# A change to a kernel

A Trainium2 kernel in raw Bass. Each change is traced through the code before it is run; then its result is given, and at the end why.

## The inputs

From the reference program:

~~~python
D_MODEL = 1024
BATCH = 1
SEQ = 512
DEPTH = 2
GRID_W = 64
NA_HEADS = 8
NA_HEAD_DIM = 64
NA_WIN_ROWS = 8
NA_WIN_COLS = 16
NA_W = NA_HEADS * NA_HEAD_DIM
RET_HEADS = 4
RET_QK_DIM = 128
RET_V_DIM = 256
RET_CHUNK = 128
RET_QK_W = RET_HEADS * RET_QK_DIM
RET_V_W = RET_HEADS * RET_V_DIM
ROPE_BASE = 10000.0
IN_SIZES = (NA_W, NA_W, NA_W, RET_QK_W, RET_QK_W, RET_V_W, RET_V_W, D_MODEL, D_MODEL)
IN_SPLITS = tuple(int(s) for s in np.cumsum(IN_SIZES)[:-1])
D_IN = int(sum(IN_SIZES))
D_FF = 2816
CONV_W = 3
PLE_DIM = 256
LN_EPS = 1e-5
GN_EPS = 1e-6
DEEPNORM_ALPHA = (2.0 * DEPTH) ** 0.25
DEEPNORM_BETA = (8.0 * DEPTH) ** -0.25
DEPTH_2 = 1
D_MIX = D_MODEL
D_POOL = D_MIX // 2
D_SSM = D_MIX - D_POOL
POOL_WINDOWS = (2, 4, 8, 16)
N_POOL_GROUPS = len(POOL_WINDOWS)
POOL_GROUP = D_POOL // N_POOL_GROUPS
SSM_GROUP = 16
N_SSM_GROUPS = D_SSM // SSM_GROUP
SSM_STATE = 64
D_FF_2 = -(-8 * D_MODEL // (3 * 256)) * 256
RMS_EPS = 1e-6
DT_MIN = 1e-3
DT_MAX = 1e-1
def setup_inputs(seed=0):
    out = dict(first_inputs(seed))
    for name, value in second_inputs(seed + 1).items():
        if name != "x":
            out[name + "_2"] = value
    return out
def setup_inputs(seed=0):
    import zlib
    import numpy as np
    out = dict(_drawn_inputs(seed))
    spreads = {}
    factors = {'na_rpb': 48.0,
     'ret_decay_b': 21.408,
     'w_branch_a': 5.518,
     'conv_b': 8.0,
     'norm_mix_2': 6.115,
     'pool_scale_2': 6.814,
     'lam_re_2': 64.0,
     'lam_im_2': 42.6,
     'log_dt_2': 43.52,
     'b_re_2': 60.344,
     'b_im_2': 60.392,
     'c_re_2': 59.288,
     'c_im_2': 59.08,
     'b_glu_2': 200.0,
     'norm_ffn_2': 16.581,
     'norm_final_2': 22.443,
     'ret_decay_f': 23.848,
     'ln1_b': 8.0,
     'ln2_b': 8.0}
    for name, (base, spread) in spreads.items():
        noise = np.random.default_rng([zlib.crc32(name.encode()), seed]).standard_normal(out[name].shape)
        drawn = base * np.exp(spread * noise) if base else spread * noise
        out[name] = __import__('jax').numpy.asarray(drawn.astype(out[name].dtype))
    for name, factor in factors.items():
        out[name] = (out[name] * factor).astype(out[name].dtype)
    return out
~~~

## The kernel

This version passes the check below. Parts that the changes do not touch are left out, as marked.

~~~python
import concourse.bass as bass
from concourse import mybir
from contextlib import ExitStack
F32 = mybir.dt.float32
F32R = mybir.dt.float32r
ALU = mybir.AluOpType
ACT = mybir.ActivationFunctionType
P = 128
T = 512
D = 1024
KT = D // P
DEPTH = 2
GRID_W, ROWS, WIN_ROWS, WIN_COLS = 64, 8, 8, 16
# ... lines 14 to 16 left out
KEYS = 4 * HC * ROWS
# ... lines 18 to 21 left out
ALPHA = (2.0 * DEPTH) ** 0.25
LN_EPS, GN_EPS, RMS_EPS = 1e-5, 1e-6, 1e-6
# ... lines 24 to 44 left out
MIX = DEPTH
# ... lines 46 to 51 left out
N_UNITS = DEPTH * LAYER_U + MIX_U
# ... lines 53 to 60 left out
NORM_C, POOLS_C, SKIP_C, BGLU_C, HALF_C, QUART_C, INV_C = 0, 24, 28, 32, 36, 38, 42
MPAR = INV_C + SP_T * 16
# ... lines 63 to 73 left out
OUT_ORDER, OUT_EARLY = (0, 1, 6, 7, 2, 3, 4, 5), 6
# ... lines 75 to 80 left out
def build(nc, a, out):
    ctx = ExitStack()
    with ctx:
# ... lines 84 to 91 left out
        def sem(name):
            return ctx.enter_context(nc.semaphore(name))
# ... lines 94 to 103 left out
        pick = place("pick", [P, 4, P])
        ln_eps = place("ln_eps", [P, 1])
        warm = place("warm", [P, 1])
        gn_eps = place("gn_eps", [P, 1])
        lnp = place("lnp", [P, DEPTH, 4, KT])
        convp = place("convp", [P, DEPTH, 4, 2 * FT])
        decay = place("decay", [P, 2, DEPTH * RET_H])
        decay_a = place("decay_a", [P, 2 * DEPTH * RET_H])
        decay_b = place("decay_b", [P, 2 * DEPTH * RET_H])
# ... lines 113 to 137 left out
        bias = place("bias", [P, 2, KEYS], offset=z_at + 8192)
# ... lines 139 to 160 left out
        rstd = place("rstd", [P, T], offset=a_at + 16384)
# ... lines 162 to 167 left out
        rms_sb = place("rms_sb", [P, T], offset=z_sum_at)
# ... lines 169 to 173 left out
        mpar = place("mpar", [P, MPAR])
# ... lines 175 to 195 left out
        run = [place(f"run{i}", [P, T], offset=c_at + 8192 + 2048 * i) for i in range(2)]
# ... lines 197 to 217 left out
        out_t = place("out_t", [P, KT, T], offset=xh_at)
        rstd_3 = place("rstd_3", [P, T], offset=xh_at + KT * T * 4)
# ... lines 220 to 231 left out
        U_BANK, S_BANK, T_BANK, Y_BANK, O_BANK = bank[0:2], bank[2:4], bank[4:6], bank[6], bank[7]
# ... lines 233 to 235 left out
        C_BANK, R_BANK, SHIFT_BANK = S_BANK[0], S_BANK[0], S_BANK[1]
        LN_SQ, LN_SHIFT = U_BANK[0][:, 0:P], S_BANK[1][:, 0:P]
# ... lines 238 to 271 left out
        shift_sq, shift_kept, var_ready = sem("late_mean_squared"), sem("late_mean_kept"), sem("ln_variance")
# ... lines 273 to 275 left out
        rstd_spread = sem("rstd_spread")
        lstd, lrstd, normed = sem("ln_std"), sem("ln_rstd"), sem("ln_normed")
# ... lines 278 to 280 left out
        conv_mid, conv_left = sem("conv_centre"), sem("conv_left")
        gelu_done, glu_done = sem("gelu_done"), sem("glu_done")
        g_hi_s, g_lo_s = sem("g_hi_done"), sem("g_lo_done")
        out_done = sem("out_done")
        c_in, b_in, wb_in, wp_in = sem("ssm_c_in"), sem("ssm_b_states_in"), sem("ssm_b_in"), sem("w_pool_in")
        lam_in, log_dt_in = sem("eigenvalues_in"), sem("log_dt_in")
        mpar_in = sem("mixer_small_params_in")
        prep, lam_step, powers_ready, c_ready = sem("ssm_prep_step"), sem("ssm_eigenvalue_step"), sem("ssm_phase_powers"), sem("ssm_c_powers")
        phase_c, phase_s = sem("phase_cosines"), sem("phase_sines")
        wb_step, wb_ready, wb_apart = sem("ssm_b_step"), sem("ssm_b_powers"), sem("ssm_b_apart")
        kernel_done, kernel_ready = sem("ssm_kernel_done"), sem("ssm_kernel_ready")
        pool_step, pooled, pool_done = sem("pool_step"), sem("pooled"), sem("pool_product")
        pool_scaled = sem("pool_scaled")
        rms_copied = sem("rms_scale_copied")
        v_done, v_read = sem("ssm_block_inputs"), sem("ssm_block_inputs_read")
        turned, scanned, state_part = sem("ssm_turned"), sem("ssm_scanned"), sem("ssm_state_part")
        state_re, state_im = sem("ssm_state_re"), sem("ssm_state_im")
        y_done, y_skip, y_gelu = sem("ssm_y_done"), sem("ssm_y_skip"), sem("ssm_y_gelu")
        yg_hi_s, yg_lo_s, y_ssm = sem("yg_hi"), sem("yg_lo"), sem("y_ssm")
        mix_hi_s, mix_lo_s = sem("mix_hi"), sem("mix_lo")
        silu_done, hidden_done = sem("silu_done"), sem("hidden_done")
        gu_hi, gu_lo = sem("hidden_hi"), sem("hidden_lo")
        rms_set = sem("rms_eps_set")
        dve_passed = sem("dve_passed")
        block = ctx.enter_context(nc.Block())
        def stand(eng, passed):
# ... lines 307 to 327 left out
        def free_before(L, r, i=0):
            return L * (LAYER_R // 2) + i + r // 2 + 1
        def after_result(L, r, i=0):
            return bank_free[r % 2], free_before(L, r, i) + 1
        @block.sync
        def _(sp):
            def load(s, u):
                src = a["w"][u] if isinstance(u, int) else a["w"][bass.ds(u, 1)].rearrange("s p n -> p (s n)")
                sp.dma_start(stage[s][:, :, :].rearrange("p t n -> p (t n)"), src).then_inc(landed[s], 16)
            def load_x(i, first, end):
                sp.dma_start(z[:, first:end, :], a["x"][:, first:end, :]).then_inc(x_in[i], 16)
# ... lines 339 to 344 left out
            sp.dma_start(delta[:, :], a["delta"]).then_inc(delta_in, 16)
            load(3, 3)
            for dst, src in ((ident, "ident"), (pick, "pick")):
                sp.dma_start(dst[:], a[src]).then_inc(pe_params_in, 16)
            sp.dma_start(masks_raw[0][:, :, :], a["masks"]).then_inc(masks_in, 16)
            sp.dma_start(rope[:, :, :], a["rope"]).then_inc(cos_sin_in, 16)
            sp.dma_start(dt[:, 0, :], a["log_dt"]).then_inc(log_dt_in, 16)
            sp.dma_start(mpar[:, :], a["mpar"]).then_inc(mpar_in, 16)
            for dst, src in ((lnp, "lnp"), (convp, "convp")):
                sp.dma_start(dst[:], a[src]).then_inc(params_in, 16)
            def load_halves(s, u, half):
                src = a["w"][u:u + 2][:, :, half * 4 * P:(half + 1) * 4 * P].rearrange("s p n -> p s n")
                sp.dma_start(stage[s][:, :, :].rearrange("p (s k) n -> p s (k n)", s=2), src).then_inc(landed[s], 16)
            mix_u = DEPTH * LAYER_U
            with sp.Fori(1, (mix_u + GLU_U0) // RING) as n:
                for s in range(RING):
                    sp.wait_ge(lo_done, n * RING + (s - RING + 1))
                    load(s, n * RING + s)
            for u in range(GLU_U0, GU_U0 + 2):
                s = u % RING
                sp.wait_ge(lo_done, mix_u + u - RING + 1)
                if u < MS_U0:
                    load(s, mix_u + STREAM_GLU + u - GLU_U0)
                elif u < MP_U0:
                    load_halves(s, mix_u + STREAM_OUT + 2 * (u - MS_U0), 1)
                elif u < GU_U0:
                    load_halves(s, mix_u + STREAM_OUT + 2 * (u - MP_U0), 0)
                else:
                    load(s, mix_u + u)
            with sp.Fori((mix_u + GU_U0 + 2) // RING, N_UNITS // RING) as n:
                for s in range(RING):
                    sp.wait_ge(lo_done, n * RING + (s - RING + 1))
                    load(s, n * RING + s)
            for first, end in ((0, 2), (2, 4), (4, 6), (6, 7), (7, 8)):
                sp.wait_ge(normed, MIX * 2 * KT + end)
                sp.dma_start(out[:, first:end, :], out_t[:, first:end, :]).then_inc(out_done, 16)
            sp.wait_ge(out_done, 16 * 5)
        @block.gpsimd
        def _(pool):
            def low_part(n, s):
                pool.wait_ge(hi_done, n * RING + (s + 1))
                pool.tensor_tensor(w_lo[s][:, :, :], stage[s][:, :, :], w_hi[s][:, :, :].bitcast(F32),
                                   ALU.subtract).then_inc(lo_done, 1)
            tt, ts = pool.tensor_tensor, pool.tensor_scalar
            lows = [0]
            def next_low():
                low_part(lows[0] // RING, lows[0] % RING)
                lows[0] += 1
# ... lines 393 to 556 left out
            def low_parts(first, end):
                for u in range(first, end):
                    low_part(u // RING, u % RING)
            pool.wait_ge(lo_done, 2)
            low_parts(2, 12)
            step_sizes()
            low_parts(12, 32)
            def add_tile(total, tiles, k, summed, before, ready):
                pool.wait_ge(*ready)
                if k > 1:
                    pool.wait_ge(summed, before + (k - 1))
                pool.tensor_tensor(total[:, :], tiles(0) if k == 1 else total[:, :], tiles(k), ALU.add).then_inc(summed, 1)
            def x_low(n, k):
# ... lines 570 to 575 stand in the diff
                if L:
                    for s in range(RING - 1):
                        low_part(base, s)
                    for k in range(KT):
                        x_low(2 * L - 1, k)
                    low_part(base, RING - 1)
                with pool.Fori(base + (1 if L else 8), base + OUT0 // RING + 1) as n:
                    for s in range(RING):
                        low_part(n, s)
                if L:
                    pool.wait_ge(moments_done, 2 * L)
# ... lines 587 to 592 stand in the diff
                down_round = DOWN0 // RING + 1
                first_round = OUT0 // RING + 3
                if L == 0:
                    lows[0] = first_round * RING
                    next_low()
                    growth_and_angle()
                    next_low()
                    exp_rest(x, turns, exp2[:, :], next_low)
                    exp_series(mag, x, p, exp2[:, :], next_low)
                    quarter_turns()
# ... lines 603 to 611 left out
                    first_round = lows[0] // RING
                with pool.Fori(base + first_round, base + down_round) as n:
                    for s in range(RING):
                        low_part(n, s)
                pool.wait_ge(mean_done, 2 * L + 1)
                k = 1
                for u in range(down_round * RING, LAYER_U):
                    low_part(base + u // RING, u % RING)
                    if k < KT - 1 and (u == LAYER_U - 1 or DOWN0 + ((k + 1) * FT - 1) // UT + RING <= u):
                        add_tile(z_sum, z_tile, k, z_summed, L * LN_ADDS + OUT_EARLY - 1, after_result(L, DOWN_R0 + k))
# ... lines 622 to 627 stand in the diff
            def b_powers():
                pool.wait_ge(wb_in, 16)
                ar, ai = abar[:, 0, :, :], abar[:, 1, :, :]
                t0, t1 = (t[:, :, :] for t in t_b)
                for n, j in enumerate(range(BT - 2, -1, -1)):
                    br, bi, nr, ni = (w_b[:, i, c, :, :] for i in (j + 1, j) for c in (0, 1))
                    if n:
                        pool.wait_ge(wb_ready, 2 * n)
                    tt(nr, br, ar, ALU.mult).then_inc(wb_step, 1)
                    tt(t0, bi, ai, ALU.mult).then_inc(wb_step, 1)
# ... lines 638 to 643 left out
            def pooling(g):
# ... lines 645 to 660 left out
                tt(mean[:, 0:16], src[:, 0:16], mpar[:, INV_C + 16 * g:INV_C + 16 * g + 16], ALU.mult).then_inc(*pool_next())
# ... lines 662 to 684 left out
                mixer_low(u)
            with pool.Fori(mixer_round + 6, mixer_round + (MDOWN_U0 + 10) // RING) as n:
                for s in range(RING):
                    low_part(n, s)
            sq_tile = lambda k: sq_3[k % 4][:, :]
            k = 1
            for u in range(MDOWN_U0 + 10, MIX_U):
                if k < KT - 1 and MDOWN_U0 + ((k + 1) * FT - 1) // UT + RING < u:
                    add_tile(rstd_3, sq_tile, k, sq_summed, KT - 2, (squared, (MIX * 2 + 2) * KT + (k + 1)))
                    k += 1
                low_part(mixer_round + u // RING, u % RING)
            for k in range(k, KT - 1):
                add_tile(rstd_3, sq_tile, k, sq_summed, KT - 2, (squared, (MIX * 2 + 2) * KT + (k + 1)))
        @block.tensor
        def _(pe):
            def passes(dst, lhs, rhs, start, stop, swapped=False):
                for n, (i, j) in enumerate(((0, 0), (0, 1), (1, 0))):
                    mm = pe.matmul(dst, lhs[i], rhs[j], start=start and n == 0, stop=stop and n == 2)
                return mm
            def take_unit(L, u, i=0):
                pe.wait_ge(lo_done, L * LAYER_U + i + u + 1)
            def take_bank(L, r, i=0):
                pe.wait_ge(bank_free[r % 2], free_before(L, r, i))
                return U_BANK[r % 2]
            def wt(u, k):
                s = u % RING
# ... lines 711 to 759 left out
            def attention(L, t):
                it = L * 4 + t
                ui, ri = t * 12, t * 6
                def take_score(n):
# ... lines 764 to 767 left out
                    return S_BANK[n % 2]
# ... lines 769 to 885 left out
            def ln_moment(dst, tile, first=False, last=False):
                for i in range(4):
                    mm = pe.matmul(dst[32 * i:32 * i + 32, :], mean_w[:, 0:32], tile[:, i * P:(i + 1) * P], start=first, stop=last)
                return mm
            def ln_spread(dst, rows, ready, done):
                pe.wait_ge(*ready)
                for i in range(4):
                    mm = pe.matmul(dst[:, i * P:(i + 1) * P], pick[:, i, :], rows, start=True, stop=True)
                mm.then_inc(done, 1)
            def spread_shift(n):
                ln_spread(SHIFT_BANK, rstd[:, P:2 * P], (shift_kept, n + 1), shift_spread)
            def spread_scale(n):
                ln_spread(R_BANK, rstd[:, 0:P], (lrstd, n + 1), rstd_spread)
            def square_sum(tile, first, last):
                for i in range(4):
                    mm = pe.matmul(S_BANK[1][32 * i:32 * i + 32, 0:P], mean_w[:, 0:32], tile[:, i * P:(i + 1) * P], start=first, stop=last)
                return mm
            def mean_square(n, total, last):
                i = n - MIX * 2 - 1
                pe.wait_ge(sq_summed, i * (KT - 2) + (KT - 2))
                square_sum(total, True, False)
                pe.wait_ge(squared, n * KT + KT)
                square_sum(last, False, True).then_inc(square_mean, 1)
            def spread(n, rs):
                pe.wait_ge(lrstd, n + 1)
                for i in range(4):
                    mm = pe.matmul(S_BANK[0][:, i * P:(i + 1) * P], pick[:, i, :], rs[:, 0:P], start=True, stop=True)
                mm.then_inc(rstd_spread, 1)
            def square_term(n, k, squares):
                pe.wait_ge(squared, n * KT + (k + 1))
                mm = square_sum(squares[k % len(squares)], k == 0, k == KT - 1)
                if k == KT - 1:
                    mm.then_inc(square_mean, 1)
            def variance(n, squares):
                for k in range(KT):
                    square_term(n, k, squares)
            def out_proj(L):
                def merged_parts(k):
                    pe.wait_ge(merged_lo, L * 8 + (k + 1))
                    return merged_p[:, k, :], merged_p[:, 8 + k, :]
# ... lines 926 to 930 left out
                def squares_inside(k):
                    if k == 6:
                        pe.wait_ge(bank_free[0], free_before(L, PLE_R0))
                        for c in range(4):
                            pe.wait_ge(squared, n * KT + (c + 1))
                            ln_moment(LN_SQ, sq_out[squares[c]], first=c == 0)
# ... lines 937 to 947 left out
                ln_moment(LN_SHIFT, z[:, 6, :], first=True)
# ... lines 949 to 991 left out
            def down_layer(L):
# ... lines 993 to 997 left out
                if L == DEPTH - 1:
# ... lines 999 to 1003 left out
                ln_moment(LN_SQ, z_sum, first=True)
                pe.wait_ge(*after_result(L, DOWN_R0 + KT - 1))
                ln_moment(LN_SHIFT, z[:, 7, :], first=True, last=True).then_inc(shift_done, 1)
                pe.wait_ge(squared, n * KT + KT)
                ln_moment(LN_SQ, sq[0], last=True).then_inc(moments_done, 1)
                if L == DEPTH - 1:
                    conv_kernel(1)
                spread_shift(n)
                if L == DEPTH - 1:
                    conv_kernel(2)
                spread_scale(n)
                if L == DEPTH - 1:
                    conv_kernel(3)
            def mixer():
                n0 = MIX * 2
# ... lines 1019 to 1084 left out
                for k in range(KT + 1):
                    if k < KT:
                        pe.wait_ge(x_hi, n0 * KT + (k + 1))
                        for u in range(3):
                            high_passes(dst[u][:, :], wt(MIN_U0 + u, k), xm_parts(k), k == 0)
                    if k:
                        pe.wait_ge(x_lo, n0 * KT + k)
# ... lines 1092 to 1095 left out
                variance(n0, sq_1)
                spread(n0, rstd_1)
# ... lines 1098 to 1124 left out
                def second_norm(k):
                    if k == 6:
                        mean_square(n0 + 1, rstd_2, sq_2[(KT - 1) % 4])
                    if k == KT + 1:
                        spread(n0 + 1, rstd_2)
                first_units(MIX, GU_U0, GU_R0, (n0 + 1) * KT, inside=second_norm)
                for m in range(2, 4):
                    feature_unit(MIX, GU_U0 + m, GU_R0 + m, x_parts)
                with pe.Fori(1, FT // 2) as j:
                    for m in range(4):
                        feature_unit(MIX, GU_U0 + m, GU_R0 + m, x_parts, j * 4, j * 2)
                down(MIX, MDOWN_U0, MDOWN_R0, lambda k: (gu_lo, k + 1))
                mean_square(n0 + 2, rstd_3, sq_3[(KT - 1) % 4])
                spread(n0 + 2, rstd_3)
            pe.sem_inc(unit_used, 1)
            pe.wait_ge(consts_set, 4)
            for L in range(DEPTH):
                with pe.Fori(0, 4) as t:
                    attention(L, t)
                with pe.Fori(0, 2) as i:
                    branches(L, i)
                out_proj(L)
                ple(L)
                with pe.Fori(0, FT // 2) as j:
                    for m in range(4):
                        feature_unit(L, UP0 + m, UP_R0 + m, x_parts, j * 4, j * 2)
                down_layer(L)
            mixer()
        @block.scalar
        def _(act):
            copied = lambda dst, part: act.activation(dst, part, ACT.Copy)
            def round_ahead(L, u, i=0):
# ... lines 1157 to 1160 left out
                act.activation(w_hi[s][:, :, :], stage[s][:, :, :], ACT.Copy).then_inc(hi_done, 1)
            def unit_result(L, u, i=0):
                act.wait_ge(unit_used, L * LAYER_U + i + (u + 2))
            def attention(L, t):
                it = L * 4 + t
                ui = t * 12
                def copy_out(u, dst):
                    unit_result(L, u, ui)
                    act.activation(dst, U_BANK[u % 2][:, :], ACT.Copy).then_inc(rope_in, 1)
                def copy_blocks(u, dst, scale, blocks):
                    unit_result(L, u, ui)
                    return act.activation(dst.rearrange("p (b r c) -> p b r c", b=blocks.shape[1], r=ROWS), blocks, ACT.Copy, scale=scale)
                def ret_score_hi(m):
                    act.wait_ge(s_free[m % 2], it * 6 + (4 + m // 2 + 2))
                    act.activation(pr_hi[:, m, :], pr[m % 2][:, :], ACT.Copy).then_inc(pr_hi_s, 1)
                def exps(g):
                    act.wait_ge(nmax_ready, it * 2 + (g + 1))
                    for i in range(4 * g, 4 * g + 4):
                        s = s_t[:, i, key_cols(i // 2)]
                        act.activation(s, s, ACT.Exp, bias=row_nmax[:, i:i + 1], accum_out=row_sum[:, i:i + 1])\
                            .then_inc(exp_done, 1)
                def probs_t(i):
# ... lines 1183 to 1185 left out
                    act.activation(pt[:, i % 2, :], T_BANK[i % 2][:, 0:KEYS], ACT.Copy).then_inc(pt_ready, 1)
# ... lines 1187 to 1190 left out
                act.dma_start(bias_raw[:, :, :].rearrange("p h n -> p (h n)"),
                              a["bias"][bass.ds(it, 1)].rearrange("s p n -> p (s n)")).then_inc(bias_in, 16)
                copy_blocks(1, na_k[:, :], 1.0, key_view(U_BANK[1][:, :])).then_inc(na_hi, 1)
                round_ahead(L, 1, ui)
                act.activation(warm[:, :], ln_eps[:, :], ACT.Exp)
                round_ahead(L, 2, ui)
                act.wait_ge(bias_in, it * 16 + 16)
                in_key_order(copied, bias, bias_raw, bias_set)
# ... lines 1199 to 1206 left out
                act.activation(na_v[:, :, :].rearrange("p b n -> p (b n)"), O_BANK[:, :], ACT.Copy).then_inc(v_ready, 1)
# ... lines 1208 to 1218 left out
                for k, x in enumerate((r_q, r_k)):
                    act.wait_ge(rope_ready, it * 2 + (k + 1))
                    act.activation(r_hi[k][:, :], x[:, :], ACT.Copy).then_inc(rope_hi, 1)
# ... lines 1222 to 1225 left out
                for r in (5, 6):
                    act.activation(r_v[:, 2 * (r - 5):2 * (r - 4), :].rearrange("p n c -> p (n c)"), U_BANK[r % 2][:, :], ACT.Copy)\
# ... lines 1228 to 1232 left out
                for f in range(2):
# ... lines 1234 to 1236 left out
                    if f == 0:
                        act.wait_ge(pv_done, it * 8 + 8)
                        act.activation(ya[:, bass.ds(t, 1), :].rearrange("p s (r b c) -> p (s r) b c", r=ROWS, b=CB),
                                       Y_BANK[:, :].rearrange("p (b r c) -> p r b c", b=CB, r=ROWS), ACT.Copy)\
# ... lines 1241 to 1243 left out
                act.activation(gn_std, gn_mv[:, :, 1], ACT.Sqrt, bias=gn_eps[:, :]).then_inc(std_ready, 1)
# ... lines 1245 to 1250 left out
            def branches(L, i):
# ... lines 1252 to 1260 left out
                for m in range(4):
                    round_ahead(L, BR0 + 4 + m, ui)
                    act.wait_ge(merged, it * 4 + (m + 1))
                    act.activation(merged_p[:, bass.ds(i * 4 + m, 1), :].rearrange("p s n -> p (s n)"),
                                   m_tmp[m % 2][:, :], ACT.Copy).then_inc(merged_hi, 1)
            def split_branch_inputs(L):
                act.wait_ge(ya_ready, L * 4 + 4)
                act.wait_ge(ot_read, L * 8 + 10)
                act.activation(ya_hi[:, :, :], ya[:, :, :], ACT.Copy).then_inc(br_hi, 1)
                for h in range(2):
                    act.activation(yb_hi[:, 4 * h:4 * h + 4, :], yb[:, 4 * h:4 * h + 4, :], ACT.Copy).then_inc(br_hi, 1)
            def sqrt_table():
                act.activation(warm[:, :], ln_eps[:, :], ACT.Sqrt)
# ... lines 1274 to 1280 left out
                if k == 0:
                    act.activation(z_sum[:, :], z[:, k, :], ACT.Square).then_inc(squared, 1)
                else:
                    if k > 2:
                        act.wait_ge(sq_added, L * (DOWN_EARLY - 1) + (k - 2))
                    act.activation(SQ_BANK[k % 2][:, :], z[:, k, :], ACT.Square).then_inc(squared, 1)
            def norm(L, which):
                n = L * 2 + which
                to_mixer = n == DEPTH * 2 - 1
                act.wait_ge(*after_result(L, (DOWN_R0 if which else OUT_R0) + KT - 1))
# ... lines 1291 to 1298 stand in the diff
                    act.dma_start(w_pool[:], a["w_pool"]).then_inc(wp_in, 16)
                elif which:
                    act.wait_ge(dterm, (L * 4 + 4) * 3 + 3)
                    act.activation(d_tab[:, :], d_next[:, :], ACT.Copy).then_inc(dtab_moved, 1)
                else:
                    round_ahead(L, PLE0)
                def mixer_high(k):
                    act.wait_ge(x_ready, n * KT + (k + 1))
                    act.activation(xm_hi[:, k, :], z[:, k, :], ACT.Copy, scale=mpar[:, NORM_C + k:NORM_C + k + 1]).then_inc(x_hi, 1)
                for k in range(KT):
                    b = lnp[:, bass.ds(L, 1), 2 * which + 1, k]
                    act.wait_ge(normed, n * KT + (k + 1))
                    if not to_mixer:
                        act.activation(xh[:, k, :], p_sig[k % 4][:, :], ACT.Identity, bias=b).then_inc(x_hi, 1)
                    act.activation(z[:, k, :], p_sig[k % 4][:, :], ACT.Identity, bias=b).then_inc(x_ready, 1)
# ... lines 1314 to 1324 left out
            def up(L, j):
                it = L * FT + j * 2
                for c in range(2):
                    for half, buf in ((0, conv_a), (1, conv_b)):
# ... lines 1329 to 1332 left out
                        act.activation(buf[c][:, :], U_BANK[half][:, :], ACT.Identity,
                                       scale=convp[:, bass.ds(L, 1), 1, ch].rearrange("p l c -> p (l c)"),
                                       bias=convp[:, bass.ds(L, 1), 3, ch].rearrange("p l c -> p (l c)")).then_inc(conv_mid, 1)
# ... lines 1336 to 1338 left out
                    act.activation(g_hi[:, bass.ds(j * 2 + c, 1), :].rearrange("p s n -> p (s n)"), conv_b[c][:, :],
                                   ACT.Copy).then_inc(g_hi_s, 1)
            def root(n, dst, ready):
                act.wait_ge(*ready)
                act.wait_ge(rms_set, 1)
                act.activation(dst[:, 0:P], S_BANK[1][:, 0:P], ACT.Sqrt, bias=rms_eps[:, :]).then_inc(lstd, 1)
# ... lines 1345 to 1349 left out
            def mixer():
                n0 = MIX * 2
                ahead = lambda u: round_ahead(MIX, u) if u + 3 < MIX_U else None
                after = lambda r: (bank_free[r % 2], free_before(MIX, r) + 1)
                def b_apart(j):
# ... lines 1355 to 1358 left out
                    for h in range(2):
                        act.activation(w_b2[:, j, :, :, h, :].rearrange("p c q n -> p (c q) n"),
                                       w_b[:, j, :, :, :].rearrange("p c q n -> p (c q) n"), ACT.Copy,
                                       scale=mpar[:, HALF_C + h:HALF_C + h + 1]).then_inc(wb_apart, 1)
                def pool_out(g):
                    scale = mpar[:, POOLS_C + g:POOLS_C + g + 1]
                    act.wait_ge(pool_done, g + 1)
                    bank = (Y_BANK, O_BANK, V_BANKS[:, 0, :], V_BANKS[:, 1, :])[g]
                    act.activation(mix_hi[:, g, :], bank[:, :], ACT.Copy, scale=scale).then_inc(mix_hi_s, 1)
                    act.activation(u_all[:, g, :], bank[:, :], ACT.Copy, scale=scale).then_inc(pool_scaled, 1)
                def gelu_high(q):
# ... lines 1370 to 1375 left out
                    act.activation(yg_hi[:, q, :], y, ACT.Copy).then_inc(yg_hi_s, 1)
                for k in range(KT):
                    square(n0, k, sq_1, (x_ready, (n0 - 1) * KT + (k + 1)))
                b_apart(BT - 1)
                b_apart(BT - 2)
                root(n0, rstd_1, (square_mean, 1))
# ... lines 1382 to 1386 left out
                for h in range(4):
                    act.activation(k_conv[:, :, :, h * 2 * SCH:(h + 1) * 2 * SCH].rearrange("p q k n -> p (q k) n"),
                                   T_BANK[0][:, 0:SP_T * BT * 2 * SCH].rearrange("p (a n) -> p a n", n=2 * SCH), ACT.Copy,
                                   scale=mpar[:, QUART_C + h:QUART_C + h + 1]).then_inc(kernel_ready, 1)
# ... lines 1391 to 1397 left out
                def gate(m):
# ... lines 1399 to 1404 left out
                    act.activation(glu_sig[m % 2][:, :], U_BANK[m % 2][:, :], ACT.Sigmoid,
                                   bias=mpar[:, BGLU_C + m:BGLU_C + m + 1]).then_inc(bank_free[m % 2], 1)
                def ssm_high(m):
                    act.wait_ge(y_ssm, m + 1)
                    act.activation(mix_hi[:, SP_T + m, :], u_all[:, SP_T + m, :], ACT.Copy).then_inc(mix_hi_s, 1)
# ... lines 1410 to 1427 left out
                for m in range(KT):
                    if m % 2 == 0:
                        ahead(MP_U0 + m // 2)
                    square(n0 + 1, m, sq_2, after(MP_R0 + m))
                    act.activation(xh[:, m, :], z[:, m, :], ACT.Copy,
                                   scale=mpar[:, NORM_C + KT + m:NORM_C + KT + m + 1]).then_inc(x_hi, 1)
                root(n0 + 1, rstd_2, (square_mean, 2))
                with act.Fori(0, FT // 2) as j:
                    for c in range(2):
                        u = GU_U0 + 2 * c
                        round_ahead(MIX, u, j * 4)
                        act.wait_ge(bank_free[0], free_before(MIX, GU_R0 + 2 * c, j * 2) + 1)
                        act.activation(silu[c][:, :], scaled[c][:, :], ACT.Silu).then_inc(silu_done, 1)
                        round_ahead(MIX, u + 1, j * 4)
                        act.wait_ge(hidden_done, j * 2 + (c + 1))
                        act.activation(g_hi[:, bass.ds(j * 2 + c, 1), :].rearrange("p s n -> p (s n)"), hidden[c][:, :],
                                       ACT.Copy).then_inc(gu_hi, 1)
                sqrt_table()
                sq_m = 0
                for u in range(DOWN_U):
                    ahead(MDOWN_U0 + u)
                    while sq_m < KT and ((sq_m + 1) * FT - 1) // UT < u:
                        square(n0 + 2, sq_m, sq_3, after(MDOWN_R0 + sq_m))
                        sq_m += 1
                for m in range(sq_m, KT):
                    square(n0 + 2, m, sq_3, after(MDOWN_R0 + m))
                root(n0 + 2, rstd_3, (square_mean, 3))
            act.sem_inc(bank_free[0], 1)
            act.sem_inc(bank_free[1], 1)
            act.dma_start(decay[:], a["decay"]).then_inc(decay_in, 16)
            act.dma_start(stage[1][:, :, :].rearrange("p t n -> p (t n)"), a["w"][1]).then_inc(landed[1], 16)
            act.wait_ge(consts_set, 2)
            act.activation(warm[:, :], ln_eps[:, :], ACT.Copy)
            def first_high(n):
                act.wait_ge(landed[n], 16)
                act.activation(w_hi[n][:, :, :], stage[n][:, :, :], ACT.Copy).then_inc(hi_done, 1)
            act.wait_ge(decay_in, 16)
            flat = decay[:, :, :].rearrange("p d n -> p (d n)")
            act.activation(decay_a[:, :], flat, ACT.Abs).then_inc(decay_step, 1)
            act.wait_ge(decay_step, 1)
            act.activation(decay_a[:, :], decay_a[:, :], ACT.Exp, scale=-1.0).then_inc(decay_step, 1)
            act.wait_ge(decay_step, 2)
            act.activation(decay_a[:, :], decay_a[:, :], ACT.Ln, bias=1.0).then_inc(decay_step, 1)
            first_high(0)
            for k in range(KT):
                if k < 2 or k % 2 == 0:
                    act.wait_ge(x_in[k if k < 2 else 1 + k // 2], 16)
                act.activation(xh[:, k, :], z[:, k, :], ACT.Copy).then_inc(x_hi, 1)
# ... lines 1476 to 1478 left out
            for L in range(DEPTH):
# ... lines 1480 to 1486 left out
                for k in range(KT):
                    round_ahead(L, OUT0 + k)
                    if k == 0:
                        act.wait_ge(p_in, L * 16 + 16)
                        act.activation(p_hi[:, :, :], p_raw[:, :, :], ACT.Copy).then_inc(p_hi_s, 1)
# ... lines 1492 to 1504 left out
                if L == DEPTH - 1:
# ... lines 1506 to 1511 left out
                for k in range(DOWN_U):
                    round_ahead(L, DOWN0 + k)
                    if L == DEPTH - 1 and k == DOWN_U - 4:
# ... lines 1515 to 1517 left out
                    if L < DEPTH - 1 and k == 8:
# ... lines 1519 to 1527 left out
        def _(dve):
# ... lines 1529 to 1537 left out
            def attention(L, t, last=False):
# ... lines 1539 to 1542 left out
                def mask_scores(p):
                    dve.wait_ge(bias_set, it * 4 + 4)
                    def add_bias(i):
                        cols = key_cols(i // 2)
                        dve.wait_ge(score_done, it * 12 + (i + 1))
                        dve.tensor_tensor(s_t[:, i, cols], (T_BANK if i // 2 == 1 else S_BANK)[i % 2][:, score_cols(i // 2)],
                                          bias[:, i % 2, cols], ALU.add)\
# ... lines 1550 to 1567 left out
                def normalise(g):
                    dve.wait_ge(exp_done, it * 8 + (4 * g + 4))
                    dve.reciprocal(row_inv[:, 4 * g:4 * g + 4], row_sum[:, 4 * g:4 * g + 4]).then_inc(inv_ready, 1)
# ... lines 1571 to 1586 left out
                def na_low(i, hi, scale):
                    dve.wait_ge(na_hi, it * 2 + (i + 1))
                    blocks, n, view = (CB, P, block_view) if i == 0 else (HB, 64, key_view)
                    for b in range(blocks):
                        part = slice(b * n, (b + 1) * n)
                        op = dve.scalar_tensor_tensor(out=na_lo[i][:, part].rearrange("p (r c) -> p r c", r=ROWS),
                                                      in0=view(U_BANK[i][:, :])[:, b], scalar=scale,
# ... lines 1594 to 1620 left out
                def decay_scores(m):
                    dve.wait_ge(score_done, it * 12 + (9 + m))
                    dve.scalar_tensor_tensor(out=pr[m % 2][:, :], in0=(O_BANK if m == 2 else S_BANK[m % 2])[:, :], scalar=RET_DK ** -0.5,
# ... lines 1624 to 1654 left out
                dve.reciprocal(gn_inv, gn_std).then_inc(ginv_ready, 1)
# ... lines 1656 to 1694 left out
            def residual_out(L):
# ... lines 1696 to 1698 left out
                def centre(k):
# ... lines 1700 to 1703 left out
                    scale = KT / OUT_EARLY / (ALPHA if k == KT - 1 else 1.0)
                    dve.scalar_tensor_tensor(out=z[:, k, :], in0=C_BANK[:, :], scalar=-scale, in1=z[:, k, :],
# ... lines 1706 to 1724 left out
                            centre(c)
                    if k == 1:
                        dve.wait_ge(p_hi_s, L + 1)
                        stand(dve, dve_passed)
                        dve.tensor_tensor(p_lo[:, :, :], p_raw[:, :, :], p_hi[:, :, :].bitcast(F32), ALU.subtract).then_inc(p_lo_s, 1)
            def norm(L, which):
                n = L * 2 + which
                to_mixer = n == DEPTH * 2 - 1
                dve.wait_ge(shift_done, n + 1)
                dve.tensor_copy(rstd[:, P:2 * P], LN_SHIFT).then_inc(shift_kept, 1)
# ... lines 1735 to 1742 stand in the diff
                    dve.tensor_tensor(z[:, k, :], z[:, k, :], SHIFT_BANK[:, :], ALU.subtract).then_inc(shifted, 1)
                def scale(k):
                    if k == 0:
                        dve.wait_ge(rstd_spread, n + 1)
                    elif k >= 4:
                        dve.wait_ge(x_ready, n * KT + (k - 3))
                    dve.wait_ge(shifted, n * KT + (k + 1))
                    dve.scalar_tensor_tensor(out=p_sig[k % 4][:, :], in0=z[:, k, :], scalar=lnp[:, bass.ds(L, 1), 2 * which, k],
                                             in1=R_BANK[:, :], op0=ALU.mult, op1=ALU.mult).then_inc(normed, 1)
                def mixer_low(k):
                    dve.wait_ge(x_hi, n * KT + (KT + k + 1))
                    dve.scalar_tensor_tensor(out=xm_lo[:, k, :], in0=z[:, k, :], scalar=mpar[:, NORM_C + k:NORM_C + k + 1],
# ... lines 1755 to 1758 left out
                for k in range(KT):
                    scale(k)
# ... lines 1761 to 1802 left out
            def residual_down(L):
# ... lines 1804 to 1826 left out
                for m in range(KT):
# ... lines 1828 to 1838 left out
                    if L < DEPTH - 1 and m == 1:
                        dve.wait_ge(delta_in, L * 16 + 32)
                        decay_table(L * 4 + 4, d_next, d_next_tmp)
                    if L == DEPTH - 1 and m == 0:
                        c_first()
                    if L == DEPTH - 1 and m in (1, 2):
                        c_power(2 * m - 2)
                        c_power(2 * m - 1)
                    if L == DEPTH - 1 and m == 3:
                        phase_first()
                        for l in range(LEVELS - 2):
                            phase_level(l)
# ... lines 1851 to 1857 stand in the diff
                    g = mpar[:, NORM_C + 2 * KT + k:NORM_C + 2 * KT + k + 1]
                    dve.scalar_tensor_tensor(out=out_t[:, k, :], in0=z[:, k, :], scalar=g, in1=S_BANK[0][:, :],
                                             op0=ALU.mult, op1=ALU.mult).then_inc(normed, 1)
            prep_steps = [0]
            def step():
                prep_steps[0] += 1
                return prep, 1
            def settled():
                return prep, prep_steps[0]
            tt, stt, ts = dve.tensor_tensor, dve.scalar_tensor_tensor, dve.tensor_scalar
            def phase_first():
                dve.wait_ge(powers_ready, N_POW)
                dve.memset(ph_c[:, :, 0:1], 1.0).then_inc(phase_c, 1)
# ... lines 1871 to 1886 left out
            def c_first():
                s_cr, s_ci, den = (st[:, i, :] for i in (2, 3, 5))
                dve.wait_ge(powers_ready, N_POW)
                dve.reciprocal(den, den).then_inc(*step())
# ... lines 1891 to 1918 left out
            def state_tiles(q):
# ... lines 1920 to 1941 left out
                    scan(zi, m)
                dve.wait_ge(scanned, 8 * q + 4)
                tt(t1, zr, s, ALU.mult).then_inc(state_part, 1)
                tt(zr, zr, c, ALU.mult).then_inc(state_part, 1)
                dve.wait_ge(scanned, 8 * q + 8)
                tt(t0, zi, s, ALU.mult).then_inc(state_part, 1)
                tt(zi, zi, c, ALU.mult).then_inc(state_part, 1)
                dve.wait_ge(state_part, 4 * q + 3)
                tt(zr, zr, t0, ALU.subtract).then_inc(state_re, 1)
                dve.wait_ge(state_part, 4 * q + 4)
# ... lines 1952 to 1958 stand in the diff
                dve.wait_ge(rms_copied, 1)
                for m in range(SP_T):
                    src = (*U_BANK, Y_BANK, O_BANK)[m]
                    unit_result(MIX, MIN_U0 + m)
                    dve.tensor_tensor(u_all[:, SP_T + m, :], src[:, :], rms_sb[:, :], ALU.mult).then_inc(bank_free[m % 2], 1)
                def pool_in(m):
                    unit_result(MIX, MIN_U0 + m)
                    dve.tensor_tensor(u_all[:, m - SP_T, :], U_BANK[m % 2][:, :], rms_sb[:, :], ALU.mult)\
                        .then_inc(bank_free[m % 2], 1)
                for q in range(SP_T):
# ... lines 1969 to 1972 left out
                def skip(q):
                    y = u_all[:, SP_T + q, :]
                    dve.wait_ge(y_done, q + 1)
                    dve.scalar_tensor_tensor(out=y, in0=y, scalar=mpar[:, SKIP_C + q:SKIP_C + q + 1],
# ... lines 1977 to 2025 left out
                mix_low(3)
                ssm_half(6)
                ssm_half(7)
                def scaled_low(k):
                    dve.wait_ge(x_hi, (n0 + 1) * KT + (k + 1))
                    dve.scalar_tensor_tensor(out=xl[:, k, :], in0=z[:, k, :], scalar=mpar[:, NORM_C + KT + k:NORM_C + KT + k + 1],
                                             in1=xh[:, k, :].bitcast(F32), op0=ALU.mult, op1=ALU.subtract).then_inc(x_lo, 1)
                for m in range(KT):
                    dve.wait_ge(bank_free[(MS_R0 + m) % 2], free_before(MIX, MS_R0 + m) + 1)
                    add_half(m, MP_R0 + m, MP_U0 + m // 2, MP_M0 + m // 2)
# ... lines 2036 to 2042 stand in the diff
                dve.wait_ge(rms_copied, 2)
                with dve.Fori(0, FT // 2) as j:
                    for c in range(2):
                        unit_result(MIX, GU_U0 + 2 * c, j * 4)
                        dve.tensor_tensor(scaled[c][:, :], U_BANK[0][:, :], rms_sb[:, :], ALU.mult).then_inc(bank_free[0], 1)
                        unit_result(MIX, GU_U0 + 2 * c + 1, j * 4)
                        dve.tensor_tensor(hidden[c][:, :], U_BANK[1][:, :], rms_sb[:, :], ALU.mult).then_inc(bank_free[1], 1)
                        dve.wait_ge(silu_done, j * 2 + (c + 1))
                        dve.wait_ge(bank_free[1], free_before(MIX, GU_R0 + 2 * c + 1, j * 2) + 1)
                        dve.tensor_tensor(hidden[c][:, :], hidden[c][:, :], silu[c][:, :], ALU.mult).then_inc(hidden_done, 1)
# ... lines 2053 to 2065 left out
                last_norm(n0 + 2)
# ... lines 2067 to 2070 left out
            dve.memset(ln_eps[:, :], LN_EPS).then_inc(consts_set, 1)
# ... lines 2072 to 2090 left out
            for L in range(DEPTH):
# ... lines 2092 to 2174 left out
def layout(inp):
# ... lines 2176 to 2179 left out
    for i in range(DEPTH):
# ... lines 2181 to 2184 left out
    a["p"] = np.ascontiguousarray(inp["p"][:, 0].transpose(0, 2, 1).reshape(DEPTH, PLE_T, P, T).transpose(0, 2, 1, 3))
# ... lines 2186 to 2188 left out
    a["decay"] = np.ascontiguousarray(np.broadcast_to(rates[None], (P, 2, DEPTH * RET_H)))
# ... lines 2190 to 2193 left out
    spread = table[:, :, dr[:, None, None, :, None], dc[None, :, :, None, :] + 16]
    a["bias"] = np.ascontiguousarray(spread.reshape(DEPTH, 4, 2, P, 3 * P).transpose(0, 1, 3, 2, 4)).reshape(DEPTH * 4, P, 6 * P)
    a["ident"] = np.eye(P, dtype=f32)
    a["pick"] = np.repeat((np.arange(P)[:, None] == 32 * np.arange(4)).astype(f32)[:, :, None], P, 2)
# ... lines 2198 to 2204 left out
    for m, j in enumerate((0, 1, CB - 1)):
        q = 16 * j + cols
        first = np.clip(q - WIN_COLS // 2, 0, GRID_W - WIN_COLS)
        key = 16 * (j - 1) + 16 * np.arange(3)[:, None] + cols[None, :]
        ok = (key[None] >= first[:, None, None]) & (key[None] < first[:, None, None] + WIN_COLS)
# ... lines 2210 to 2236 left out
    a["mpar"] = np.concatenate(cols + [(part // SCH % 2 == np.arange(2)).astype(f32),
# ... lines 2238 to 2251 left out
~~~

## The check

Each version is built for the chip and then run in the instruction-level simulator with its race detector on. The run must end, and the outputs must be finite and agree with the reference within bounds. A version can fail by a data race, a semaphore race, a deadlock, NaN or inf, wrong values, a read of memory that it has not written, or a refusal by the build. The simulator fills memory that was never written with NaN and refuses most reads of bytes that still belong to an earlier tile. The race detector takes semaphore waits and drains, with what follows from them, as order. Queue order serves between TensorE's matmuls and transposes, except in the row-tile case below; on another engine it does not order a compute instruction's write after an earlier compute instruction's read, whatever the distance. It also counts as data races, when nothing orders them, two engines on one PSUM bank and 32-partition quadrant, reads included; two matmuls from different row tiles of one tiling mode into one bank and quadrant; and two Pool instructions in which different Q7 cores both read or both write the same 16 partitions, the cores being counted from each operand's start partition. A wait on an engine's compute instruction covers its earlier compute instructions. Most reads of SBUF or PSUM bytes last written under another tensor's name are refused, padding included.

## Change 1, to the kernel above

~~~diff
--- before.py
+++ after.py
@@ -570,6 +570,9 @@
                 pool.wait_ge(x_hi, n * KT + (KT + k + 1))
                 pool.wait_ge(x_ready, n * KT + (k + 1))
                 tt(xl[:, k, :], z[:, k, :], xh[:, k, :].bitcast(F32), ALU.subtract).then_inc(x_lo, 1)
+            def inverse_root(n):
+                pool.wait_ge(var_ready, n + 1)
+                pool.tensor_scalar(rstd[:, 0:P], rstd[:, 3 * P:4 * P], LN_EPS, -0.5, ALU.add, ALU.pow).then_inc(lrstd, 1)
             z_tile = lambda k: z[:, k, :]
             for L in range(DEPTH):
                 base = L * LAYER_U // RING
@@ -587,6 +590,8 @@
                 for k in range(KT):
                     if 1 <= k < OUT_EARLY:
                         add_tile(z_sum, z_tile, k, z_summed, L * LN_ADDS, after_result(L, OUT_R0 + k))
+                    if k == KT - 1:
+                        inverse_root(2 * L)
                     low_part(base + OUT0 // RING + 1 + k // RING, k % RING)
                 for k in range(KT):
                     x_low(2 * L, k)
@@ -622,6 +627,7 @@
                         k += 1
                 for k in range(k, KT - 1):
                     add_tile(z_sum, z_tile, k, z_summed, L * LN_ADDS + OUT_EARLY - 1, after_result(L, DOWN_R0 + k))
+                inverse_root(2 * L + 1)
             mixer_round = DEPTH * LAYER_U // RING
             def mixer_low(u):
                 low_part(mixer_round + u // RING, u % RING)
@@ -1291,8 +1297,6 @@
                 act.activation((sq[0] if which else sq_out[7])[:, :], z[:, 7, :], ACT.Square).then_inc(squared, 1)
                 act.wait_ge(shift_kept, n + 1)
                 act.activation(rstd[:, 2 * P:3 * P], rstd[:, P:2 * P], ACT.Square).then_inc(shift_sq, 1)
-                act.wait_ge(var_ready, n + 1)
-                act.activation(rstd[:, 0:P], rstd[:, 3 * P:4 * P], ACT.Sqrt, bias=ln_eps[:, :]).then_inc(lstd, 1)
                 if to_mixer:
                     round_ahead(MIX, MIN_U0)
                     act.dma_start(w_b[:, BT - 1, :, :, :], a["w_b"]).then_inc(wb_in, 16)
@@ -1735,8 +1739,6 @@
                 dve.wait_ge(moments_done, n + 1)
                 dve.wait_ge(shift_sq, n + 1)
                 dve.tensor_tensor(rstd[:, 3 * P:4 * P], LN_SQ, rstd[:, 2 * P:3 * P], ALU.subtract).then_inc(var_ready, 1)
-                dve.wait_ge(lstd, n + 1)
-                dve.reciprocal(rstd[:, 0:P], rstd[:, 0:P]).then_inc(lrstd, 1)
                 def shift(k):
                     if k == 0:
                         dve.wait_ge(shift_spread, n + 1)
@@ -1851,7 +1853,7 @@
                     if L == DEPTH - 1 and m in (4, 5):
                         phase_level(LEVELS - 6 + m)
             def last_norm(n):
-                dve.wait_ge(lstd, n + 1)
+                dve.wait_ge(lstd, n - 2 * DEPTH + 1)
                 dve.reciprocal(rstd_3[:, 0:P], rstd_3[:, 0:P]).then_inc(lrstd, 1)
                 dve.wait_ge(rstd_spread, n + 1)
                 for k in range(KT):
@@ -1952,7 +1954,7 @@
                 tt(zi, zi, t1, ALU.add).then_inc(state_im, 1)
             def mixer():
                 n0 = MIX * 2
-                dve.wait_ge(lstd, n0 + 1)
+                dve.wait_ge(lstd, 1)
                 dve.reciprocal(rstd_1[:, :], rstd_1[:, :]).then_inc(lrstd, 1)
                 dve.wait_ge(rstd_spread, n0 + 1)
                 dve.tensor_copy(rms_sb[:, :], S_BANK[0][:, :]).then_inc(rms_copied, 1)
@@ -2036,7 +2038,7 @@
                     if m:
                         scaled_low(m - 1)
                 scaled_low(KT - 1)
-                dve.wait_ge(lstd, n0 + 2)
+                dve.wait_ge(lstd, 2)
                 dve.reciprocal(rstd_2[:, 0:P], rstd_2[:, 0:P]).then_inc(lrstd, 1)
                 dve.wait_ge(rstd_spread, n0 + 2)
                 dve.tensor_copy(rms_sb[:, :], S_BANK[0][:, :]).then_inc(rms_copied, 1)
~~~

### Trace

1. Hunks in order.
 - Pool gains `inverse_root(n)`: wait `var_ready >= n+1`, read `rstd[:, 3P:4P]`, write `rstd[:, 0:P]`, increment `lrstd`.
 - It is called with `2*L` in the out-projection loop at `k == KT-1`, before that trip's `low_part`.
 - It is called with `2*L+1` after the last `add_tile` of the layer.
 - ACT `norm` loses its wait on `var_ready` and the Sqrt that incremented `lstd`.
 - DVE `norm` loses its wait on `lstd` and the reciprocal that incremented `lrstd`.
 - `last_norm` and the two mixer waits on `lstd` are lowered by four.

2. Is the new instruction legal? Input and output are SBUF fp32 `[128, 128]` slices from partition 0, with two immediates, so no PSUM operand reaches Pool. The value is (var + 1e-5)^-0.5, the same as reciprocal(Sqrt(var + eps)). The variance is a mean square minus a squared mean of centred data, and the old Sqrt would also have failed on a negative argument. The Trainium skill does not list the ALU operations Pool accepts, so `ALU.pow` stays a small open risk.

3. Counts on `lstd`. `norm` ran four times (n = 0..3) and incremented four times; now only `root` increments. `root(n0)`, `root(n0+1)` and `root(n0+2)` give 1, 2 and 3. The waits are 1, 2, and `n - 2*DEPTH + 1` = 6 - 4 + 1 = 3. All printed waits agree.

4. Counts on `lrstd`. Pool gives 1..4 for n = 0..3, and DVE then gives 5, 6, 7 in the mixer. PE waits `n + 1` in `spread_scale` (1..4) and in `spread` (5..7).
 Could a DVE increment meet a Pool-intended wait? DVE's fifth follows `lstd >= 1`, which needs `square_mean`. That comes from PE after `spread_scale(3)` in PE program order, and PE there had waited for `lrstd >= 4`. Pool's own increments are likewise separated: `var_ready` for n+1 comes from DVE after `scale(k)` of n, behind `rstd_spread`. No wait has two possible suppliers.

5. Data on `rstd`, n = 0. DVE writes `3P:4P` and increments `var_ready` on that instruction; Pool waits for 1, so the read is ordered, and the bytes carry the name `rstd`.
 Pool's write of `0:P` must follow earlier users of those bytes, aliases included. `var_ready` covers earlier DVE work. Through `moments_done` it covers PE up to the last moment, and through `shift_sq` ACT up to its square. The removed ACT write relied on `var_ready` plus ACT's own history, and that history is behind `shift_sq`. The write is therefore as well ordered as before, including against earlier Pool reads.

6. Data on `rstd` afterwards. PE reads `rstd[:, 0:P]` in `spread_scale(n)` after `lrstd >= n+1`. The next write (n = 1, a middle trip) follows `var_ready >= 2`, which is behind DVE's `rstd_spread >= 1`, hence behind PE's read. DVE's next write of `3P:4P` must follow Pool's read: Pool → `lrstd` → PE → `rstd_spread` → DVE. That holds for n = 3 too, after which the mixer's work follows `normed`.

7. PSUM. DVE reads `LN_SQ` in `U_BANK[0]` before `var_ready`. `R_BANK` is `C_BANK`, whose DVE reads in `centre` also precede `var_ready`. PE writes `R_BANK` only after `lrstd`, which still carries that order through Pool. ACT's bank uses up to `shift_sq` are carried too.

8. Does the first placement deadlock? Slots run s = 0..3 as `load(3, 3)` and the `u + 3` look-ahead indicate, so RING is taken as 4. The Fori before ends with the round of `OUT0`. Trips k = 0..6 issue seven more lows before `inverse_root`, reaching at least OUT0 + 7 whatever the remainder of OUT0.
 All eight output units therefore have their lows before Pool blocks, so PE can reach `moments_done`. Trip 7's low may need the high part that ACT makes in `round_ahead(L, PLE0)`, and that now waits for less than before. Trip 6's high comes from ACT's loop before `norm`. The adds for k = 1..5 are already issued, so `z_sum` is not starved.

9. Second placement, n = 1 and n = 3. All lows through LAYER_U - 1 and adds k = 1..6 are issued before Pool blocks. `var_ready` then needs PE's `moments_done`, DVE's copy and ACT's square, none of which needs a next-layer low.
 At L = 1, PE runs `conv_kernel(1)` and `conv_kernel(2)` after `moments_done` and before its wait on `lrstd`. Even if they need Pool's `b_powers`, which follow `inverse_root(3)`, Pool is released by `moments_done`, which precedes them. No cycle is visible. The loads of the mixer's first four units need lows already issued.

10. What did ACT's removed `var_ready` wait also protect? Between it and `normed` ACT runs, besides `round_ahead(MIX, MIN_U0)` for n = 3, three things.
 - For n = 0 and 2: `round_ahead(L, PLE0)`, writing a `w_hi` slot; its body is left out. Output unit matmuls precede the `shift_done` that `shift_kept` follows.
 - For n = 1: `d_tab` is overwritten after `dterm >= 15`. DVE's earlier reads of it are behind `shift_kept`.
 - For n = 3: DMAs into `w_b` and `w_pool`. These may now be issued before PE's last `ln_moment(LN_SQ, sq[0], last=True)`, which comes after `shift_done`, and before DVE's subtract.

11. Can those DMAs hit live bytes? PE's down products and its `z_sum` and z-tile moments are complete by `shift_done`. Reads of `sq[0]`, `mean_w` and the `rstd` statistics remain open, and so do ACT's own write of `sq[0]` and read of `z[:, 7, :]` in its Square. A race would need `w_b[:, BT-1]` or `w_pool` to overlay one of these. The placement lines are left out, so no overlap is shown. `rstd` itself was live through the reciprocal and spread, and the old DMA was already concurrent with those, so an overlay of `rstd` is excluded by the base passing. `sq[0]` remains the open spot.

12. DVE neighbours. With the `lstd` wait gone, `shift(k)` rewrites z after `shift_spread`. PE's reads of z precede `moments_done`, ACT's Square of `z[:, 7, :]` precedes `shift_sq`, and Pool's adds feed the moments. DVE waited for these before its subtract, so the removed wait protected nothing else. ACT's later writes of z and `xh` still wait for `normed`.

13. Weighing. The arithmetic is equivalent, counts and chains close, and both Pool placements avoid a cycle. The riskiest new access is Pool's write of `rstd[:, 0:P]`, closed by `pool.wait_ge(var_ready, n + 1)` before it and `lrstd` after it. The residual risks are an unseen overlay of `sq[0]` by the `w_b` or `w_pool` DMA, and the acceptance of `pow` on Pool. The forecast is a pass.

Verdict before the run: it passes the check (chance of passing: 77 in 100).

### Result

The version was refused by the build.

~~~text
AssertionError: tensor_scalar on nc.gpsimd: op0=add and op1=pow must each be one of bypass, add, subtract, mult, max, min, is_equal, is_gt, is_ge, is_le, is_lt, the Pool engine's TENSOR_SCALAR op set (neuron-cc: NCC_IXCG966 "Instruction engine check failed (Pool)"; a bit-vector op pair is a Vector-engine-only form there, NCC_IBIR766). not_equal and the bit-vector ops run on nc.vector.tensor_scalar; divide, pow, mod and abs_max on neither engine's tensor_scalar
  line 2250, in kernel: build(nc, dram, out)
  line 382, in build: @block.gpsimd
  line 594, in _: inverse_root(2 * L)
  line 575, in inverse_root: pool.tensor_scalar(rstd[:, 0:P], rstd[:, 3 * P:4 * P], LN_EPS, -0.5, ALU.add, ALU.pow).then_inc(lrstd, 1)
~~~

## Trying a fix

The message refuses the `tensor_scalar` in `inverse_root`, reached from `inverse_root(2 * L)`: op0=add is in the Pool set, op1=pow is not, and pow is allowed on neither engine's `tensor_scalar`. The line that sets it off is the added `pool.tensor_scalar(..., LN_EPS, -0.5, ALU.add, ALU.pow)`. Step 2 left exactly this operation open. The second call, `inverse_root(2 * L + 1)`, uses the same line. A repair has to keep the inverse root on Pool without pow in a `tensor_scalar`. The message limits only that form, so the power can be asked of `tensor_tensor`, with -0.5 as a tile. `rstd[:, 2 * P:3 * P]` is free once `var_ready` shows that DVE has read the squares. The epsilon is added first, and a semaphore must order the power after both writes.

~~~diff
--- before.py
+++ after.py
@@ -274,5 +274,5 @@
         z_summed, sq_summed, square_mean = sem("z_summed"), sem("squares_summed"), sem("square_mean_done")
         squared = sem("squared")
-        rstd_spread = sem("rstd_spread")
+        rstd_spread, root_step = sem("rstd_spread"), sem("ln_root_step")
         lstd, lrstd, normed = sem("ln_std"), sem("ln_rstd"), sem("ln_normed")
         x_ready = sem("x_ready")
@@ -573,5 +573,8 @@
             def inverse_root(n):
                 pool.wait_ge(var_ready, n + 1)
-                pool.tensor_scalar(rstd[:, 0:P], rstd[:, 3 * P:4 * P], LN_EPS, -0.5, ALU.add, ALU.pow).then_inc(lrstd, 1)
+                pool.memset(rstd[:, 2 * P:3 * P], -0.5).then_inc(root_step, 1)
+                pool.tensor_scalar(rstd[:, 0:P], rstd[:, 3 * P:4 * P], LN_EPS, 1.0, ALU.add, ALU.mult).then_inc(root_step, 1)
+                pool.wait_ge(root_step, 2 * n + 2)
+                tt(rstd[:, 0:P], rstd[:, 0:P], rstd[:, 2 * P:3 * P], ALU.pow).then_inc(lrstd, 1)
             z_tile = lambda k: z[:, k, :]
             for L in range(DEPTH):
~~~

The `tensor_scalar` now uses add and mult, both in the printed set. `root_step` reaches 2, 4, 6 and 8, which match the waits for n = 0..3. ACT's next write of the exponent columns follows `lrstd`, `rstd_spread` and `shift_kept`. The main risk is that Pool's `tensor_tensor` refuses pow as well; one more semaphore and unseen overlays of `rstd` are smaller ones. An acceptance by the build is somewhat likelier than a refusal. Chance of passing: 60 in 100.

The patched version passed the check.

The pass confirms that Pool's `tensor_tensor` takes `ALU.pow` here and that the values stay within bounds; that acceptance was not printed before the run, and the patched version was not run on a chip. The patch cures the fault for the check and keeps the root on Pool. It gives up the single instruction: each norm now has a memset, an add, a wait and the power. Both calls share the mended definition.

## Why change 1 failed

The rule that decides the case is the engine's operation set for one instruction form, and it comes from the assertion: Pool's `tensor_scalar` takes only the listed operations. The set belongs to the form, since `tensor_tensor` with `ALU.pow` passed. Before the change, the root was an ACT `Sqrt` with `bias=ln_eps[:, :]` followed by a DVE `reciprocal`, so no power was asked of Pool. No semaphore or buffer plays a part.

On a chip. The build refuses this version, so no program exists and nothing reaches a chip.

The trace in hindsight. Step 2 went wrong. It checked memory, dtype, start partition and immediates, then left `ALU.pow` as a small open risk, and step 13 carried it into a pass.

The printed code offered a warning. Its visible Pool arithmetic uses only `ALU.subtract`, `ALU.add` and `ALU.mult`, and the inverse roots shown are an ACT `Sqrt` followed by a DVE `reciprocal`. That did not prove a refusal: the same operation passed in Pool's `tensor_tensor`, and the operation list that decides the case came with the message.

The `lrstd` counts of step 4 and the lowered `lstd` waits of step 3 are unchanged in the patched version, which passed. So are the two Pool placements of steps 8 and 9.

Step 11 left `sq[0]` open. The patched version still issues the `w_b` and `w_pool` DMAs without ACT's wait on `var_ready`, and the race detector reported nothing there. The order in steps 5 to 7 held for the patched sequence, which adds a write of `rstd[:, 2 * P:3 * P]` that the trace did not have to consider.

To carry over. When a change moves arithmetic to Pool's `tensor_scalar`, check each ALU operation against the set that this engine accepts in this instruction form before tracing semaphores. `pow` is refused there and, by the message, on Vector's `tensor_scalar` as well, while Pool's `tensor_tensor` took it.
